# A change to a kernel

A Trainium2 kernel in raw Bass. Each change is traced through the code before it is run; then its result is given, and at the end why.

## The inputs

From the reference program:

~~~python
D_MODEL = 1024
BATCH = 1
SEQ = 256
DEPTH = 2
CTX_LEN = 256
GRID_W = 64
ROPE_BASE = 10000.0
EPS = 1e-6
DA_HEADS = 4
DA_DIM = 64
DA_VDIM = 2 * DA_DIM
Q_BLOCK = 128
SW_HEADS = 8
SW_KV_HEADS = 2
SW_GROUP = SW_HEADS // SW_KV_HEADS
SW_DIM = 64
WINDOW = 128
RT_HEADS = 4
RT_KDIM = 64
RT_VDIM = 128
RT_CHUNK = 128
BRANCH_W = 512
N_BRANCH = 3
SPLIT_SIZES = (
    DA_HEADS * 2 * DA_DIM, DA_HEADS * 2 * DA_DIM, DA_HEADS * DA_VDIM,
    SW_HEADS * SW_DIM, SW_KV_HEADS * SW_DIM, SW_KV_HEADS * SW_DIM,
    RT_HEADS * RT_KDIM, RT_HEADS * RT_KDIM, RT_HEADS * RT_VDIM,
    RT_HEADS * RT_VDIM,
    N_BRANCH * D_MODEL,
)
D_IN = sum(SPLIT_SIZES)
N_EXPERTS = 16
N_GROUPS = 4
EXPERTS_PER_GROUP = N_EXPERTS // N_GROUPS
TOP_K = 2
D_EXPERT = 512
kernel_name = "hybrid_diffusion_trunk_diffattn_swa_retnet_groupmoe"
_drawn_inputs = setup_inputs
def setup_inputs(seed: int = 0) -> dict:
    key = jax.random.key(seed)
    ks = jax.random.split(key, 24)
    nrm = lambda k, shape, s: jax.random.normal(k, shape, jnp.float32) * s
    L, D, E, F = DEPTH, D_MODEL, N_EXPERTS, D_EXPERT
    gamma_logit = jnp.log(2.0 ** (5.0 + jnp.arange(RT_HEADS, dtype=jnp.float32)) - 1.0)
    return {
        "x": nrm(ks[0], (BATCH, SEQ, D), 1.0),
        "c": nrm(ks[1], (BATCH, D), 1.0),
        "ctx": nrm(ks[2], (BATCH, CTX_LEN, D), 1.0),
        "c_ctx": nrm(ks[3], (D,), 1.0),
        "w_ada": nrm(ks[4], (L, D, 6 * D), 0.5 * D ** -0.5),
        "b_ada": nrm(ks[5], (L, 6 * D), 0.01),
        "norm_mix_g": 1.0 + nrm(ks[6], (L, D), 0.05),
        "norm_ffn_g": 1.0 + nrm(ks[7], (L, D), 0.05),
        "w_in": nrm(ks[8], (L, D, D_IN), D ** -0.5),
        "diff_lambda": nrm(ks[9], (L, 4, DA_DIM), 0.1),
        "diff_subln_g": 1.0 + nrm(ks[10], (L, DA_VDIM), 0.05),
        "swa_sink": nrm(ks[11], (L, SW_HEADS), 0.5),
        "ret_decay": gamma_logit + nrm(ks[12], (L, 2, RT_HEADS), 0.1),
        "ret_gn_g": 1.0 + nrm(ks[13], (L, RT_HEADS * RT_VDIM), 0.05),
        "w_branch": nrm(ks[14], (L, N_BRANCH, BRANCH_W, D), BRANCH_W ** -0.5),
        "w_out": nrm(ks[15], (L, D, D), D ** -0.5),
        "router_w": nrm(ks[16], (D, E), D ** -0.5),
        "router_b": nrm(ks[17], (E,), 0.01),
        "w_exp_gate": nrm(ks[18], (L, E, D, F), D ** -0.5),
        "w_exp_up": nrm(ks[19], (L, E, D, F), D ** -0.5),
        "w_exp_down": nrm(ks[20], (L, E, F, D), F ** -0.5),
        "final_g": 1.0 + nrm(ks[21], (D,), 0.05),
    }
def setup_inputs(seed=0):
    import zlib
    import numpy as np
    out = dict(_drawn_inputs(seed))
    spreads = {}
    factors = {'swa_sink': 8.0}
    for name, (base, spread) in spreads.items():
        noise = np.random.default_rng([zlib.crc32(name.encode()), seed]).standard_normal(out[name].shape)
        drawn = base * np.exp(spread * noise) if base else spread * noise
        out[name] = jnp.asarray(drawn.astype(out[name].dtype))
    for name, factor in factors.items():
        out[name] = (out[name] * factor).astype(out[name].dtype)
    return out
~~~

## The kernel

This version passes the check below. Parts that the changes do not touch are left out, as marked.

~~~python
import math
from contextlib import ExitStack
import numpy as np
import concourse.bass as bass
from concourse import mybir
ALU = mybir.AluOpType
ACT = mybir.ActivationFunctionType
AX = mybir.AxisListType
F32 = mybir.dt.float32
BF16 = mybir.dt.bfloat16
I32 = mybir.dt.int32
P = 128
D = 1024
KD = D // P
SEQ = 256
CTX = 256
TOK = CTX + SEQ
NT = TOK // P
XT = CTX // P
DEPTH = 2
GRID_W = 64
EPS = 1e-6
HD = 64
SCALE = HD ** -0.5
DA_H, SW_H, SW_KV, RT_H = 4, 8, 2, 4
WINDOW = P
BW = 512
KB = BW // P
EXPERTS = 16
GROUPS = 4
FE = 512
KF = FE // P
COLS = 256
RING = 6
TILE = KD * COLS
CAPS = ((P,) * 4 + (96,) * 6 + (64,) * 6, (64,) * EXPERTS)
RUN = ((0, 1, 10, 2, 4, 11, 3, 12, 5, 6, 7, 8, 9, 13, 14, 15), tuple(range(EXPERTS)))
FIXED = 2
WAYS = ((3, 3, 2), (3, 3, 3))
CHIP = (2, EXPERTS)
MARK_IN = 4
LISTS = (1, 2)
# ... lines 43 to 48 stand in the diff
    [0, 512, 512, 512, 512, 128, 128, 256, 256, 512, 512]))
W_IN_TILES = GATES // COLS
IN_ORDER = (tuple(range(CV // COLS, CG // COLS)) + tuple(range(CQ // COLS, CV // COLS)) + tuple(range(CG // COLS, W_IN_TILES))
            + tuple(range(BQ // COLS, CQ // COLS)) + tuple(range(BQ // COLS)))
ADA_GROUPS = 3
ADA_TILES = ADA_GROUPS * KD
ADA_W = MODS * P // ADA_GROUPS
DIRECT = 8
C_ID, C_COS, C_SIN, C_TRI, C_ONE, C_TOK, C_MUP, C_MLO, C_E, C_PRI, C_TIE, C_NUM, C_END = (int(v) for v in np.cumsum(
    [0, P, SEQ, SEQ, P, P, 2 * NT, P, P, EXPERTS, EXPERTS, EXPERTS, P]))
TAB = 384
def shape_constants():
    q = HD // 4
    inv = np.float32(10000.0) ** (-np.arange(q, dtype=np.float32) / np.float32(q))
    t = np.arange(SEQ)
    rows, cols = (t // GRID_W).astype(np.float32), (t % GRID_W).astype(np.float32)
    ang = np.concatenate([rows[:, None] * inv, cols[:, None] * inv], axis=-1).astype(np.float32)
    d = np.arange(P) % HD
    cos, sin = np.cos(ang)[:, d % 32].T, np.sin(ang)[:, d % 32].T
    sin = np.where((d < 32)[:, None], -sin, sin)
    c = np.zeros((P, C_END), np.float32)
    i = np.arange(P)
    c[:, C_ID:C_ID + P] = np.eye(P)
    c[:, C_COS:C_COS + SEQ] = cos
    c[:, C_SIN:C_SIN + SEQ] = sin
    c[:, C_TRI:C_TRI + P] = i[:, None] < i[None, :]
# ... lines 75 to 96 left out
def token_pieces(cap):
    pieces, at, col = [], 0, 0
    while at < cap:
        w = max(n for n in (32, 64, P) if n <= cap - at)
# ... lines 101 to 103 left out
def stores(cap):
    return sum(n for _, _, n, _ in token_pieces(cap))
def weight_tiles():
# ... lines 107 to 119 left out
    for l in range(DEPTH):
        ada = iter(range(DIRECT if l == 0 else 0, ADA_TILES))
        for n, j in enumerate(IN_ORDER):
            add(("in", l, j))
            if l == 0:
                for _ in range(ada_after(n) - ada_after(n - 1)):
# ... lines 126 to 152 left out
class Moe:
    def __init__(self, sem, name):
        self.gate = sem(name + "_gate_ready")
        self.up = sem(name + "_up_ready")
        self.rowsT = sem(name + "_rows_turned")
# ... lines 158 to 160 left out
        self.rowsT_kept = sem(name + "_rows_kept")
# ... lines 162 to 171 left out
class More:
    def __init__(self, sem, name):
# ... lines 174 to 177 left out
        self.rowsT = sem(name + "_rows_turned")
# ... lines 179 to 187 left out
def trunk(nc, x, c, ctx, c_ctx, w_ada, b_ada, norm_mix_g, norm_ffn_g, w_in, diff_lambda, diff_subln_g,
# ... lines 189 to 192 left out
    ada_v = w_ada.rearrange("l (k p) (g c) -> l g k p c", p=P, g=ADA_GROUPS)
# ... lines 194 to 205 left out
    with ExitStack() as stack:
# ... lines 207 to 261 left out
        arena = sb("arena", ARENA)
        def region(at, n):
            assert at + n <= ARENA
            return arena[:, at:at + n]
        def chunks(at, k, n=TOK):
            return region(at, k * n).rearrange("p (k t) -> p k t", k=k)
        cqT, ckT, cv, cg = chunks(2048, 2), chunks(3072, 2), chunks(4096, NT, BW), chunks(0, NT, BW)
        aqT, akT, av = chunks(6144, 4), chunks(8192, 4), chunks(10240, NT, BW)
        bqT, bkT, bv = chunks(12288, 4), chunks(14336, 2), chunks(15360, NT, P)
        prob = chunks(15872, 2, 1024)
        probT = region(17920, 1024)
        o_tok = [chunks(0, NT, BW), None, chunks(18944, NT, BW)]
        bk_raw = region(20992, TOK)
        rope_tmp = chunks(23040, 2, SEQ)
        fin_tmp = [region(14848, BW), None, region(23552, BW)]
        oT = [chunks(12288, KB), chunks(20992, KB), chunks(2048, KB)]
        yT = [region((4096 if m < 4 else 16896) + TOK * m, TOK) for m in range(KD)]
        sig = chunks(23040, 2, TOK)
        diag = chunks(1280, NT, P)
        junk = region(14336, 512).bitcast(BF16)
        ret_c = region(15872, 8 * TAB).rearrange("p (a u) -> p a u", a=4)
        ret_t = chunks(18944, 2, 2 * TAB)
        lam_in = region(0, DEPTH * 4 * HD)
        lam_t = region(512, DEPTH * 2 * HD)
        rows_in = chunks(1024, 2, P)
        mod_at = ((13824, 24064, 24576), (24064, 24576, 14336))
# ... lines 288 to 294 stand in the diff
        f_tok = ret_flat[:, D:3 * D].rearrange("p (t d) -> p t d", t=NT - XT)
        ffn_row = chunks(6144, 4, D)
        ffn_rows = (((ffn_row[:, 0, :], ffn_row[:, 2, :]), (ffn_row[:, 1, :], ffn_row[:, 3, :])),
                    (None, (region(6144, D), region(7168, D))))
        h_tok = chunks(10240, NT, D)
        junk2 = region(17920, 512).bitcast(BF16)
        big = lambda at: [region(at, 2 * TILE)]
        more_sets = (([big(20992), [hT_flat]], [big(3072), [region(16384, TILE), ret_flat[:, 0:TILE]]], [big(7168)]),
                     ([[res_flat[:, 0:TILE], ret_flat[:, 0:TILE]], [hT_flat]], [big(8192), big(3072)], [big(20992), big(14336)]))
        rows_e, rowsT_of = region(0, D), (chunks(1024, KD, P), chunks(1024, KD, MORE))
        y_bufs = ((region(2048, D), region(11264, D)), (region(2048, 512), region(2560, 512)))
        mix_tmp = region(2048, D)
        y_tok = [region(at + 2 * D * (t % 2), 2 * D).rearrange("p (c d) -> p c d", c=2)
                 for at in (20992, 3072) for t in range(2)]
        more_y = (region(7168, 512), region(2048, 512))
        silu_of, hid_of = (region(14336, FE), region(1536, FE // 2)), (region(14848, FE), region(1792, FE // 2))
        hidT_of = (chunks(15360, KF, P), chunks(19456, KF // 2, P))
        rows_at = (chunks(14848, NT, P), chunks(1792, NT - XT, MORE))
        marks_of = (chunks(15872, NT, P), chunks(19712, NT - XT, P))
        marksT_of = ((chunks(18944, NT, P), chunks(18944 + NT * P, NT, P)), (chunks(19968, NT - XT, P),))
        g2_halves = (chunks(19968, 2, 512), chunks(20224, 1, 512))
        ident = cst[:, C_ID:C_ID + P]
        cosT, sinT = cst[:, C_COS:C_COS + SEQ], cst[:, C_SIN:C_SIN + SEQ]
        below, every = tri_ones[:, 0:P], tri_ones[:, P:2 * P]
        tok_parts = tri_ones[:, 2 * P:2 * P + 2 * NT].rearrange("p (t a) -> p t a", a=2)
        slot_num = cst[:, C_NUM:C_NUM + P]
# ... lines 321 to 325 left out
        ps = stack.enter_context(nc.psum_tensor("ps", [P, 8, 512], F32))
# ... lines 327 to 332 left out
        rows_zeroed, mods_row = sem("rows_zeroed"), sem("mods_row_ready")
# ... lines 334 to 337 left out
        mods_a = sem("mods_a_ready")
# ... lines 339 to 357 left out
        placed, dest_ready, count_ready = sem("places_ready"), sem("dest_ready"), sem("count_ready")
# ... lines 359 to 366 left out
        moe = Moe(sem, "moe")
        more = [More(sem, f"more{l}") for l in range(DEPTH)]
        more_added, dve_step, pool_step = sem("more_results_added"), sem("dve_step"), sem("pool_step")
# ... lines 370 to 427 left out
        def mixer_plan(l):
# ... lines 429 to 435 left out
            def job(i, ahead=()):
                wt, form, _, width, _, tok, _ = jobs[l][i]
# ... lines 438 to 474 left out
            for n, wt in enumerate(IN_ORDER):
# ... lines 476 to 486 left out
                if l == 0:
                    for _ in range(ada_after(n) - ada_after(n - 1)):
                        add(0.858, "ada", 0, next(ada))
                    for g in range(1, ADA_GROUPS):
# ... lines 491 to 541 left out
            return plan + [entry for _, entry in steps]
# ... lines 543 to 584 left out
        def cap_of(l, i):
            return CAPS[l][RUN[l][i]]
# ... lines 587 to 594 left out
        def stored(l, i):
            return 16 * (sum(stores(cap_of(m, n)) for m in range(l) for n in range(i % 2, EXPERTS, 2) if not on_chip(m, n))
                         + sum(stores(cap_of(l, n)) for n in range(i % 2, i + 1, 2) if not on_chip(l, n)))
# ... lines 598 to 600 left out
        rows_by = [2 if max(c) > 64 else 1 for c in CAPS]
        def y_of(l, i):
            return y_bufs[l][i % 2]
        def kept_by_dve(l, i):
            own = lambda m, n: (2 - first_tile(m) // XT) * on_chip(m, n) or cap_of(m, n) > 64
# ... lines 606 to 609 left out
        def results_kept(eng, l, i):
            if not on_chip(l, i):
                eng.wait_ge(moe.y_act, kept_by_act(l, i))
            if on_chip(l, i) or cap_of(l, i) > 64:
# ... lines 614 to 627 left out
        def in_slot_before(l, s):
            return [key for key, (at, _, _) in zip(order, slots) if at == s and key[1] <= l + (key[0] == "ada")
# ... lines 630 to 638 left out
        def _(sp):
# ... lines 640 to 650 left out
            def load(n):
                s, _, last = slots[n]
# ... lines 653 to 680 left out
            for l in range(DEPTH):
# ... lines 682 to 728 left out
                if l == 0:
# ... lines 730 to 732 left out
                    sp.wait_ge(moe.rowsT, EXPERTS * l + 1)
# ... lines 734 to 767 left out
                sp.wait_ge(count_ready, l + 1)
# ... lines 769 to 804 left out
        def _(pe):
# ... lines 806 to 810 left out
            def ada_tile(l, j):
                g, k = divmod(j, KD)
                n = place[("ada", l, j)]
                if k == 0 and ADA_GROUPS * l + g > 0:
                    pe.wait_ge(mods_row, ADA_GROUPS * l + g)
                if k == 0 and g == 1:
                    pe.wait_ge(mods_a, l + 1)
# ... lines 818 to 822 left out
            def mods_turn(l):
                pe.wait_ge(mods_row, ADA_GROUPS * l + 1)
                for q in range(4):
                    last = pe.transpose(ps[:, 7, P * q:P * (q + 1)], mod_rows(l, 0)[:, 0, P * q:P * (q + 1)], ident)
# ... lines 827 to 829 left out
            pe.transpose(ps[:, 0, 0:2 * KD], rows_in[0:2 * KD, 0, :], ident[0:2 * KD, 0:2 * KD]).then_inc(cols_turned, 1)
# ... lines 831 to 833 left out
            for l in range(DEPTH):
# ... lines 835 to 908 left out
                def turn(i):
# ... lines 910 to 918 left out
                    if kind == "b":
                        pe.wait_ge(divided, of_kind(l, i, "ab"))
                        for j in range(2):
                            for k in range(nk):
                                last = pe.transpose(ps[:, 4 + j, P * k:P * (k + 1)],
                                                    prob[:, g % 2, 512 * j + P * k:512 * j + P * (k + 1)], ident)
                    else:
                        pe.wait_ge(divided, of_kind(l, i, "ab"))
                        for k in range(nk):
                            hb, kb = divmod(k, nk // 2)
                            last = pe.transpose(ps[:, 4 + hb, P * kb:P * (kb + 1)],
                                                prob[:, g % 2, P * k:P * (k + 1)], ident)
# ... lines 931 to 969 left out
                def turn_o(b, j):
# ... lines 971 to 978 left out
                    for t in range(t0, NT):
                        last = pe.transpose(ps[:, bank, P * t:P * (t + 1)], o_tok[b][:, t, P * j:P * (j + 1)], ident)
# ... lines 981 to 1012 left out
                for what, *at in plans[l]:
# ... lines 1014 to 1017 left out
                    elif what == "sum":
                        sum_tile(*at)
                    elif what == "cols":
                        pe.wait_ge(proj_dve, 6)
                        pe.wait_ge(param_in, 16 * PARAMS)
                        pe.transpose(ps[:, 6, 0:NCOL], rows_in[0:NCOL, 1, :], ident[0:NCOL, 0:NCOL]).then_inc(cols_turned, 1)
                    elif what == "unit":
                        unit(*at)
                    elif what == "turn_o":
                        turn_o(*at)
                    elif what == "gate":
                        gate(*at)
                    elif what == "branch":
                        branch(*at)
                    elif what == "ada":
                        ada_tile(*at)
                    elif what == "mods_turn":
                        mods_turn(*at)
                def turn_h2(t):
                    pe.wait_ge(h2_ready, before(nq, l) + t - t0 + 1)
                    for half in range(2):
                        u = 2 * (t - t0) + half
                        if u >= 4:
                            v = 2 * before(nq, l) + u - 4
                            pe.wait_ge(h2_act if v % 2 else h2_dve, v // 2 + 1)
                        for k in range(4):
# ... lines 1044 to 1049 stand in the diff
                    product(ps[0:EXPERTS, 6, P * (t - t0):P * (t - t0 + 1)],
                            [(rw[:, k, :], hT[:, k, P * t:P * (t + 1)]) for k in range(KD)]).then_inc(logits, 1)
                pe.wait_ge(y_acc, GB * (l + 1))
                n_out = place[("out", l, 0)]
                for t in range(t0, NT):
                    for half in range(2):
                        v = 2 * before(nq, l) + 2 * (t - t0) + half
                        if v >= 2:
                            pe.wait_ge(x_mixed, v - 1)
                        for quarter in range(2):
                            if t == t0:
                                arrived(pe, n_out + 2 * half + quarter)
                            w = kview(n_out + 2 * half + quarter)
                            last = product(ps[:, 4 + half, COLS * quarter:COLS * (quarter + 1)],
                                           [(yT[k][:, P * t:P * (t + 1)], w[:, k, :]) for k in range(KD)])
                        last.then_inc(wo_ready, 1)
                    if t > t0:
                        turn_h2(t - 1)
                    if t > t0 + 1:
                        router(t - 2)
                router(NT - 2)
                turn_h2(NT - 1)
                router(NT - 1)
                pe.wait_ge(scored, l + 1)
                for n in range(nq[l]):
# ... lines 1075 to 1080 stand in the diff
                            [(below, assign[:, t, :])] + [(every, assign[:, s, :]) for s in range(t)])
                product(ps[:, 5, 64:64 + EXPERTS], [(every, assign[:, s, :]) for s in range(nq[l])])\
                    .then_inc(placed, 1)
                def first_rows(k):
                    wid, cap = max(CAPS[l]), cap_of(l, 0)
                    return product(ps[:, 2 + wid * k // 512, wid * k % 512:wid * k % 512 + cap],
                                   [(h_tok[:, t0 + t, P * k:P * (k + 1)], rows_at[l][:, t, 0:cap])
                                    for t in range(nq[l])])
                pe.wait_ge(moe.marked, 2 * l + 1 + sum(CHIP[:l]))
                for k in range(KD // 2):
                    first_rows(k)
                pe.wait_ge(moe.marked, 2 * l + 2 + sum(CHIP[:l]))
                product(ps[:, 4, 0:2], [(next_slots[:, t, :], tok_parts[:, t0 + t, :]) for t in range(nq[l])])\
                    .then_inc(next_listed, 1)
# ... lines 1095 to 1104 stand in the diff
                                            rows_e[at:at + wid, P * j:P * (j + 1)], ident[at:at + wid, at:at + wid])
                    return last
                def gate_or_up(to, w, pieces):
                    bank, first_col = to[l]
                    for at, wid, n, col in pieces:
                        cols, col = FE // n, first_col + col
                        for j in range(KD):
                            for i in range(n):
                                last = pe.matmul(ps[wid * i:wid * (i + 1), bank, col:col + cols],
                                                 rowsT_of[l][:, j, at:at + wid],
                                                 w[j][:, cols * i:cols * (i + 1)], start=(j == 0), stop=(j == KD - 1))
                    return last
                def turn_hidden(pieces):
                    cols = sum(FE // n for _, _, n, _ in pieces)
                    for c in range(0, cols, P):
                        last = pe.transpose(ps[:, HID_AT[l], c:c + P], hid_of[l][:, c:c + P], ident)
                    return last
                def down(w, pieces):
                    for p, (at, wid, n, col) in enumerate(pieces):
                        cols = min(512, D // n)
                        for half in range(2 if n == 1 else 1):
                            for j in range(KF):
                                block, side = col // P + j % (KF // n), j // (KF // n)
                                for i in range(n):
                                    last = pe.matmul(ps[wid * i:wid * (i + 1), Y_AT[l] + p + half, 0:cols],
# ... lines 1130 to 1133 left out
                def turn_marks(i):
# ... lines 1135 to 1140 left out
                    for t in range(nq[l]):
                        last = pe.transpose(ps[:, bank, at + P * t:at + P * (t + 1)], marks_of[l][:, t, :], ident)
# ... lines 1143 to 1152 left out
                            last.then_inc(moe.summed, 1)
                def rows_of_expert(i):
                    wid = max(CAPS[l])
                    pe.wait_ge(moe.rows, gathers(l, i))
                    turn_rows(wid, wid * (i - 1) if i <= LISTS[l] else 0).then_inc(moe.rowsT, 1)
                def hidden_of_expert(i):
                    pe.wait_ge(moe.hid, EXPERTS * l + i + 1)
                    if i > 0 and on_chip(l, i - 1) and MARK_AT[l][0] == HID_AT[l]:
                        pe.wait_ge(moe.turned_kept, nth_on_chip(l, i - 1))
                    turn_hidden(token_pieces(cap_of(l, i))).then_inc(moe.hidT, 1)
                def down_of_expert(i):
                    pe.wait_ge(moe.hidT_kept, EXPERTS * l + i + 1)
                    pe.wait_ge(expert_in[i % WAYS[l][2]][2], weights_in(l, i, 2))
                    if i > 0:
                        results_kept(pe, l, i - 1)
                    down(blocks(expert_parts(l, i, 2)), token_pieces(cap_of(l, i))).then_inc(moe.down, 1)
                turned_at = marks_at(l, 1)
                for i in range(EXPERTS):
                    pieces = token_pieces(cap_of(l, i))
                    pe.wait_ge(moe.rowsT_kept, EXPERTS * before(rows_by, l) + rows_by[l] * (i + 1))
                    if i > 0 and UP_AT[l][0] == GATE_AT[l][0]:
                        pe.wait_ge(moe.hid, EXPERTS * l + i)
                    elif EXPERTS * l + i > 0:
                        pe.wait_ge(moe.silu, EXPERTS * l + i)
                    pe.wait_ge(expert_in[i % WAYS[l][0]][0], weights_in(l, i, 0))
# ... lines 1178 to 1183 stand in the diff
                        pe.wait_ge(moe.silu, EXPERTS * l + i + 1)
                    pe.wait_ge(expert_in[i % WAYS[l][1]][1], weights_in(l, i, 1))
                    gate_or_up(UP_AT, blocks(expert_parts(l, i, 1)), pieces).then_inc(moe.up, 1)
                    if i + 1 < EXPERTS:
                        rows_of_expert(i + 1)
                    if i in turned_at:
                        turn_marks(turned_at[i])
                    if i > 0:
                        down_of_expert(i - 1)
                hidden_of_expert(EXPERTS - 1)
                if CHIP[l] == EXPERTS:
                    sum_results(EXPERTS - 2)
                    turn_marks(EXPERTS - 1)
                down_of_expert(EXPERTS - 1)
                if CHIP[l] == EXPERTS:
                    sum_results(EXPERTS - 1)
                largest = pe.value_load(count_i[0:1, 0:1], min_val=0, max_val=TOK)
                with pe.If(largest > MORE):
                    m = more[l]
                    rounds = P * nq[l] // MORE
                    pieces = token_pieces(MORE)
                    results_kept(pe, l, EXPERTS - 1)
                    pe.nop().then_inc(m.go, 1)
                    with pe.Fori(0, EXPERTS) as s:
                        with pe.Fori(1, rounds) as r:
                            k = s * (rounds - 1) + r
                            pe.wait_ge(m.rows, k * 16)
                            turn_rows(P).then_inc(m.rowsT, 1)
# ... lines 1212 to 1222 left out
        def store_mods(act, l):
            act.wait_ge(mods_row, ADA_GROUPS * (l + 1))
# ... lines 1225 to 1229 left out
        def _(act):
# ... lines 1231 to 1263 left out
            for l in range(DEPTH):
# ... lines 1265 to 1271 left out
                def keep_in(t):
                    cnd = t // XT
                    act.wait_ge(mods_a, l + 1)
# ... lines 1275 to 1363 left out
                for what, *at in plans[l]:
# ... lines 1365 to 1384 left out
                    elif what == "store_mods":
# ... lines 1386 to 1388 left out
                        for cap in sorted(set(CAPS[l]) - {P}):
                            slots_of = [s for s in range(EXPERTS) if CAPS[l][s] == cap]
                            rows = y_v[slots_of[0]:slots_of[-1] + 1, cap:P, :].rearrange("e q d -> q e d")
                            act.dma_start(rows, res[cap:P, 0:1, :].broadcast_to((P - cap, len(slots_of), D)))\
# ... lines 1393 to 1423 left out
                def keep_rows(cap, wid):
                    k = 512 // wid
                    return act.activation(rowsT_of[l][:, 0:k, 0:cap],
                                          ps[:, 2, :].rearrange("p (k t) -> p k t", k=k)[:, :, 0:cap], ACT.Copy)
# ... lines 1428 to 1433 left out
                def rows_of_expert(i):
                    act.wait_ge(moe.rowsT, EXPERTS * l + i + 1)
                    keep_rows(cap_of(l, i), max(CAPS[l])).then_inc(moe.rowsT_kept, 1)
                def results_of_expert(i):
                    k, cap = EXPERTS * l + i, cap_of(l, i)
# ... lines 1439 to 1445 left out
                    for p, (at, wid, n, _) in enumerate(token_pieces(cap)):
# ... lines 1447 to 1453 left out
                rows_of_expert(0)
                for i in range(EXPERTS):
                    k, cols = EXPERTS * l + i, FE * cap_of(l, i) // P
# ... lines 1457 to 1460 left out
                    if i + 1 < EXPERTS:
                        rows_of_expert(i + 1)
# ... lines 1463 to 1470 left out
                with act.If(largest > MORE):
# ... lines 1472 to 1475 left out
                    with act.Fori(0, EXPERTS) as s:
                        with act.Fori(1, rounds) as r:
                            k = s * (rounds - 1) + r
                            act.wait_ge(m.rowsT, k)
                            keep_rows(MORE, P).then_inc(m.kept, 1)
# ... lines 1481 to 1491 left out
        def _(dve):
# ... lines 1493 to 1530 left out
            def modulation(l, g):
# ... lines 1532 to 1543 left out
                ins.then_inc(mods_row, 1)
            def keep_mods(l):
                dve.wait_ge(mods_turned, l + 1)
                dve.tensor_copy(mods[:, l, :, :].rearrange("p r (c q) -> p r c q", c=4),
                                ps[:, 7, :].rearrange("p (q c r) -> p r c q", q=4, c=4)[:, 0:2, :, :]).then_inc(mods_a, 1)
            def diagonal(l, t):
                dve.wait_ge(std_ready, roots(l, t + 1))
                step(dve.reciprocal(rstd[:, t:t + 1], rstd[:, t:t + 1]))
                dve.tensor_scalar(diag[:, t, :], ident, rstd[:, t:t + 1], None, ALU.mult).then_inc(diag_ready, 1)
# ... lines 1553 to 1559 left out
            for l in range(DEPTH):
                t0 = first_tile(l)
                lo = P * t0
                if l == 0:
# ... lines 1564 to 1567 left out
                    dve.wait_ge(mods_a, 1)
# ... lines 1569 to 1771 left out
                    dve.tensor_copy(hT[:, 0:4, P * t:P * (t + 1)],
                                    ps[:, 2 * (t - t0) % 4, :].rearrange("p (k t) -> p k t", k=4)).then_inc(h2_dve, 1)
                dve.wait_ge(g1_in, 16 * before(rows_of, l + 1))
                dve.wait_ge(y_padded, 16 * (1 + len(set(CAPS[0]) - {P})))
                for t in range(t0, NT):
                    cnd = int(t >= XT)
                    for half in range(2):
                        v = 2 * before(nq, l) + 2 * (t - t0) + half
                        cols = slice(512 * half, 512 * (half + 1))
                        if v >= 2:
                            dve.wait_ge(x_mixed, v - 1)
                        if t > t0 and half == 0:
                            dve.wait_ge(h2_ready, before(nq, l) + t - t0)
                        dve.wait_ge(wo_ready, v + 1)
                        step(dve.tensor_tensor(mix_tmp[:, cols], ps[:, 4 + half, :], g_row[:, cnd, cols], ALU.mult))
                        dve.tensor_tensor(res[:, t, cols], res[:, t, cols], mix_tmp[:, cols], ALU.add)\
                           .then_inc(x_mixed, 1)
                    if t > t0:
                        keep_h2(t - 1)
                    dve.wait_ge(std_ready, roots(l, NT + t - t0 + 1))
                    step(dve.reciprocal(rstd[:, t:t + 1], rstd[:, t:t + 1]))
                    if t == t0:
                        dve.wait_ge(ffn_in, 32 * before(rows_of, l + 1))
                    step(dve.scalar_tensor_tensor(out=mix_tmp, in0=res[:, t, :], scalar=rstd[:, t:t + 1],
                                                  in1=ffn_rows[l][cnd][0], op0=ALU.mult, op1=ALU.mult))
                    by_row = lambda a: a.rearrange("p (q k) -> p q k", k=KD)
# ... lines 1798 to 1803 stand in the diff
                wide_e = (P, n, EXPERTS)
                dve.wait_ge(scores_turned, l + 1)
                turned = ps[:, 5, 0:EXPERTS * n].rearrange("p (t e) -> p t e", e=EXPERTS)
                dve.tensor_copy(flat(score), turned)
                step(dve.tensor_tensor(flat(biased), turned, bc(rbias[:, :].unsqueeze(1), *wide_e), ALU.add))
                b4 = grp(biased)
                p6 = pairs[:, 0:n, :].rearrange("p t (g e) -> p t g e", g=GROUPS)
                at = 0
                for d in (1, 2, 3):
                    step(dve.tensor_tensor(p6[:, :, :, at:at + 4 - d], b4[:, :, :, 0:4 - d], b4[:, :, :, d:4], ALU.add))
                    at += 4 - d
                step(dve.tensor_reduce(flat(gsum), p6, AX.X, ALU.max))
                first_of(dve, step, bc, flat(gsum), flat(gsel), flat(gtmp), top[:, 0:n, :], pri[:, EXPERTS - GROUPS:EXPERTS], n, GROUPS)
                sel = bc(flat(gsel).unsqueeze(3), P, n, GROUPS, 4)
                step(dve.tensor_tensor(grp(masked), b4, sel, ALU.mult))
                step(dve.tensor_scalar(flat(gtmp), flat(gsel), -NEG, NEG, ALU.mult, ALU.add))
                step(dve.tensor_tensor(grp(masked), grp(masked), bc(flat(gtmp).unsqueeze(3), P, n, GROUPS, 4), ALU.add))
                first_of(dve, step, bc, flat(masked), flat(first), flat(rt_a), top[:, 0:n, :], pri, n, EXPERTS)
                step(dve.scalar_tensor_tensor(out=flat(masked), in0=flat(first), scalar=4 * NEG, in1=flat(masked),
                                              op0=ALU.mult, op1=ALU.add))
                first_of(dve, step, bc, flat(masked), flat(second), flat(rt_a), top[:, 0:n, :], pri, n, EXPERTS)
                dve.tensor_tensor(flat(assign), flat(first), flat(second), ALU.add).then_inc(assigned, 1)
                dve.wait_ge(placed, l + 1)
                ranks = ps[:, 5, 0:EXPERTS * n].rearrange("p (t e) -> p t e", e=EXPERTS)
                slot_of = flat(masked)
                step(dve.scalar_tensor_tensor(out=slot_of, in0=ranks, scalar=1.0, in1=flat(assign), op0=ALU.add, op1=ALU.mult))
                lists, cap = LISTS[l], cap_of(l, 0)
                dve.tensor_tensor(rows_at[l][:, 0:n, 0:cap], bc(slot_num[:, 0:cap].unsqueeze(1), P, n, cap),
                                  bc(slot_of[:, :, 0:1], P, n, cap), ALU.is_equal).then_inc(moe.marked, 1)
                cap = cap_of(l, 1)
                dve.tensor_tensor(next_slots[:, 0:n, :].rearrange("p t (a q) -> p t a q", a=lists),
                                  bc(slot_num[:, 0:cap].unsqueeze(1).unsqueeze(1), P, n, lists, cap),
                                  bc(slot_of[:, :, 1:1 + lists].unsqueeze(3), P, n, lists, cap), ALU.is_equal).then_inc(moe.marked, 1)
                dve.wait_ge(next_listed, l + 1)
                step(dve.tensor_copy(idx1[:, :], ps[:, 4, 1:2]))
                step(dve.scalar_tensor_tensor(out=idx1[:, :], in0=ps[:, 4, 0:1], scalar=16.0, in1=idx1[:, :],
                                              op0=ALU.mult, op1=ALU.add))
                dve.tensor_copy(idx1_i[:, :], idx1[:, :]).then_inc(next_idx, 1)
                counts, place_of = ps[:, 5, 64:64 + EXPERTS], e_num
                if len(set(CAPS[l])) > 1:
                    place_of, pair = rank, (P, EXPERTS, EXPERTS)
                    step(dve.scalar_tensor_tensor(out=by_rank[:, :], in0=counts, scalar=float(EXPERTS), in1=tie,
                                                  op0=ALU.mult, op1=ALU.add))
                    step(dve.tensor_tensor(versus, bc(by_rank[:, :].unsqueeze(1), *pair), bc(by_rank[:, :].unsqueeze(2), *pair),
                                           ALU.is_gt))
                    step(dve.tensor_reduce(rank[:, :], versus, AX.X, ALU.add))
                step(dve.scalar_tensor_tensor(out=flat(rt_b), in0=ps[:, 5, 0:EXPERTS * n].rearrange(
                    "p (t e) -> p t e", e=EXPERTS), scalar=float(EXPERTS), in1=bc(place_of[:, :].unsqueeze(1), *wide_e),
                    op0=ALU.mult, op1=ALU.add))
                for j, chosen in ((0, first), (1, second)):
# ... lines 1854 to 1859 stand in the diff
                    step(dve.tensor_reduce(by_rank[:, :], versus, AX.X, ALU.add))
                    dve.tensor_copy(order_i[:, :], by_rank[:, :]).then_inc(order_ready, 1)
                    dve.wait_ge(order_ready, 1)
                    step(dve.tensor_copy(by_rank[:, :], counts))
                    for cap in sorted(set(CAPS[l]) - {MORE}):
                        inside = sum(c >= cap for c in CAPS[l])
                        step(dve.tensor_scalar(versus[:, 0, :], rank[:, :], float(inside), -32.0, ALU.is_lt, ALU.mult))
                        step(dve.tensor_tensor(by_rank[:, :], by_rank[:, :], versus[:, 0, :], ALU.add))
                    counts = by_rank[:, :]
                step(dve.tensor_reduce(top[:, 0, 0:1], counts, AX.X, ALU.max))
                dve.tensor_copy(count_i[:, :], top[:, 0, 0:1]).then_inc(count_ready, 1)
                if CHIP[l]:
                    weight_of = flat(biased)
                    dve.wait_ge(count_ready, l + 1)
                    step(dve.tensor_tensor(flat(rt_a), flat(score), flat(assign), ALU.mult))
                    step(dve.tensor_reduce(top[:, 0:n, :], flat(rt_a), AX.X, ALU.add))
                    step(dve.reciprocal(top[:, 0:n, :], top[:, 0:n, :]))
                    step(dve.tensor_tensor(weight_of, flat(rt_a), bc(top[:, 0:n, :], P, n, EXPERTS), ALU.mult))
                def choose_weights():
                    on = by_rank[:, :]
                    step(dve.tensor_scalar(on, rank[:, :], EXPERTS - CHIP[l] - 0.5, None, ALU.is_gt))
                    step(dve.scalar_tensor_tensor(out=flat(rt_b), in0=slot_of, scalar=64.5,
                                                  in1=bc(on.unsqueeze(1), P, n, EXPERTS), op0=ALU.is_lt, op1=ALU.mult))
                    step(dve.tensor_scalar(flat(rt_b), flat(rt_b), -1.0, 1.0, ALU.mult, ALU.add))
                    step(dve.tensor_tensor(flat(rt_b), flat(rt_b), weight_of, ALU.mult))
                    for j, chosen in ((0, first), (1, second)):
                        step(dve.tensor_tensor(flat(rt_a), flat(rt_b), flat(chosen), ALU.mult))
                        step(dve.tensor_reduce(wsel[:, 0:n, j:j + 1], flat(rt_a), AX.X, ALU.add))
                def of_rank(i):
                    on = by_rank[:, :]
                    step(dve.tensor_scalar(on, rank[:, :], float(RUN[l][i]), None, ALU.is_equal))
                    for j, values in ((0, slot_of), (1, weight_of)):
                        step(dve.tensor_tensor(flat(rt_a), values, bc(on.unsqueeze(1), P, n, EXPERTS), ALU.mult))
                        step(dve.tensor_reduce(gsum[:, 0:n, j:j + 1], flat(rt_a), AX.X, ALU.add))
                    return gsum[:, 0:n, 0:1], gsum[:, 0:n, 1:2]
                def mark_slots(i):
                    own_slot, own_weight = (slot_of[:, :, i:i + 1], weight_of[:, :, i:i + 1]) if CHIP[l] == EXPERTS else of_rank(i)
                    if nth_on_chip(l, i) > 1:
                        dve.wait_ge(moe.turned, nth_on_chip(l, i) - 1)
                    for t in range(n):
                        ins = dve.tensor_scalar(marks_of[l][:, t, :].rearrange("p (a q) -> p a q", a=2),
# ... lines 1901 to 1908 stand in the diff
                                           ps[:, HID_AT[l], 0:P * blocks].rearrange("p (c t) -> p c t", c=blocks))
# ... lines 1910 to 1920 stand in the diff
                def results_of_expert(i):
                    k, cap = EXPERTS * l + i, cap_of(l, i)
                    if on_chip(l, i):
                        dve.wait_ge(g2_in, 16 * (6 if l == 0 else 8))
                        dve.wait_ge(moe.down, k + 1)
                        if CHIP[l] < EXPERTS:
                            dve.wait_ge(moe.y[i % 2], stored(l, i))
                        for cnd in range(2 - t0 // XT):
                            dve.tensor_tensor(y_of(l, i)[:, 512 * cnd:512 * (cnd + 1)], ps[:, Y_AT[l], :], g2_halves[l][:, cnd, :],
                                              ALU.mult).then_inc(moe.y_dve, 1)
                    elif cap > 64:
                        cols = 512 if cap == P else D // 4
                        dve.wait_ge(moe.down, k + 1)
                        if k > 1:
# ... lines 1935 to 1941 stand in the diff
                        hidden_of_expert(i - 1)
                    dve.wait_ge(moe.silu, k + 1)
                    dve.wait_ge(moe.up, k + 1)
                    multiply_hidden(cols).then_inc(moe.hid, 1)
                    if i + 1 < EXPERTS:
                        rows_of_expert(i + 1)
                    if CHIP[l] < EXPERTS and i == MARK_IN - 1:
                        choose_weights()
                    if i in marked_at:
                        mark_slots(marked_at[i])
                    if i > 0:
                        results_of_expert(i - 1)
                hidden_of_expert(EXPERTS - 1)
                results_of_expert(EXPERTS - 1)
                largest = dve.value_load(count_i[0:1, 0:1], min_val=0, max_val=TOK)
                with dve.If(largest > MORE):
                    m = more[l]
                    rounds = P * nq[l] // MORE
                    if CHIP[l] < EXPERTS:
                        all_stored(dve, l)
                    with dve.Fori(0, EXPERTS) as s:
                        with dve.Fori(1, rounds) as r:
                            k = s * (rounds - 1) + r
                            dve.wait_ge(m.rowsT, k)
                            keep_rows(MORE).then_inc(m.kept, 1)
# ... lines 1967 to 2000 left out
        def _(pool):
# ... lines 2002 to 2011 left out
            def gather(idx, cap, done):
                pool.indirect_dma_start(out=rows_e[0:cap, :], out_offset=None, in_=h_d,
                                        in_offset=bass.IndirectOffsetOnAxis(ap=idx[0:cap, 0:1], axis=0)).then_inc(done, 16)
# ... lines 2015 to 2024 left out
            for l in range(DEPTH):
# ... lines 2026 to 2028 left out
                gather(idx1_i, LISTS[l] * cap_of(l, 1), moe.rows)
# ... lines 2030 to 2039 left out
                for i in range(1 + LISTS[l], EXPERTS):
                    pool.wait_ge(moe.rowsT, EXPERTS * l + i)
                    pool.sem_inc(pool_step, 1)
                    s = RUN[l][i]
                    gather(idx_all[:, s:s + 1], cap_of(l, i), moe.rows)
                pool.wait_ge(count_ready, l + 1)
# ... lines 2046 to 2093 left out
~~~

## The check

Each version is built for the chip and then run in the instruction-level simulator with its race detector on. The run must end, and the outputs must be finite and agree with the reference within bounds. A version can fail by a data race, a semaphore race, a deadlock, NaN or inf, wrong values, a read of memory that it has not written, or a refusal by the build. The simulator fills memory that was never written with NaN and refuses most reads of bytes that still belong to an earlier tile.

## Change 1, to the kernel above

~~~diff
--- before.py
+++ after.py
@@ -43,6 +43,7 @@
 GATE_AT, UP_AT, HID_AT, Y_AT, MARK_AT = ((0, 0), (0, 0)), ((1, 0), (0, 256)), (4, 3), (5, 1), ((7, 0), (3, 256))
 SUM_BANKS = ((4, 7), (4, 5, 6, 7))
 MORE = 64
+BUSY = (24, 21)
 NEG = -1e30
 MODS = 6 * KD
 AQ, AK, AV, BQ, BK, BV, CQ, CK, CV, CG, GATES = (int(v) for v in np.cumsum(
@@ -288,7 +289,7 @@
         def mod_rows(l, g, n=1):
             return chunks(mod_at[l][g], n, 512)
         scoreT = region(1024, TOK)
-        versus = region(1536, EXPERTS * EXPERTS).rearrange("p (a b) -> p a b", a=EXPERTS)
+        versus = region(18432, EXPERTS * EXPERTS).rearrange("p (a b) -> p a b", a=EXPERTS)
         g_row = chunks(15872, 2, D)
         g2_row = chunks(12288, 2, D)
         fg_row = ret_flat[:, 0:D]
@@ -1044,6 +1045,9 @@
                             last = pe.transpose(ps[:, u % 4, P * k:P * (k + 1)],
                                                 h_tok[:, t, P * (4 * half + k):P * (4 * half + k + 1)], ident)
                         last.then_inc(h2_turned, 1)
+                def keep_busy(n):
+                    for _ in range(n):
+                        pe.matmul(ps[:, 7, 0:P], ident, ident, start=True, stop=True)
                 def router(t):
                     pe.wait_ge(h2_act, before(nq, l) + t - t0 + 1)
                     pe.wait_ge(h2_dve, before(nq, l) + t - t0 + 1)
@@ -1075,6 +1079,10 @@
                     last = pe.transpose(ps[:, 5, EXPERTS * n:EXPERTS * (n + 1)], scoreT[0:EXPERTS, P * n:P * (n + 1)],
                                         ident[0:EXPERTS, 0:EXPERTS])
                 last.then_inc(scores_turned, 1)
+                if l + 1 < DEPTH:
+                    pe.wait_ge(mods_row, ADA_GROUPS * (l + 2))
+                    pe.wait_ge(mods_a, l + 2)
+                keep_busy(BUSY[l])
                 pe.wait_ge(assigned, l + 1)
                 for t in range(nq[l]):
                     product(ps[:, 5, EXPERTS * t:EXPERTS * (t + 1)],
@@ -1095,10 +1103,6 @@
                 for k in range(KD // 2, KD):
                     last = first_rows(k)
                 last.then_inc(moe.rowsT, 1)
-                pe.wait_ge(count_ready, l + 1)
-                if l + 1 < DEPTH:
-                    pe.wait_ge(mods_row, ADA_GROUPS * (l + 2))
-                    pe.wait_ge(mods_a, l + 2)
                 def turn_rows(wid, at=0):
                     for j in range(KD):
                         last = pe.transpose(ps[:, 2 + wid * j // 512, wid * j % 512:wid * j % 512 + wid],
@@ -1178,6 +1182,8 @@
                     gate_or_up(GATE_AT, blocks(expert_parts(l, i, 0)), pieces).then_inc(moe.gate, 1)
                     if i > 1 and CHIP[l] == EXPERTS:
                         sum_results(i - 2)
+                    if i == 1:
+                        pe.wait_ge(count_ready, l + 1)
                     if i > 0:
                         hidden_of_expert(i - 1)
                     if UP_AT[l][0] == GATE_AT[l][0]:
@@ -1798,6 +1804,13 @@
                     dve.tensor_tensor(h_tok[:, t, :].rearrange("p (k q) -> p q k", k=KD), by_row(mix_tmp),
                                       by_row(ffn_rows[l][cnd][1]), ALU.add).then_inc(h2_ready, 1)
                 keep_h2(NT - 1)
+                def keep_rows(cap):
+                    return dve.tensor_copy(rowsT_of[l][:, 4:8, 0:cap], ps[:, 3, :].rearrange("p (k t) -> p k t", k=4)[:, :, 0:cap])
+                def rows_of_expert(i):
+                    if rows_by[l] == 1:
+                        return
+                    dve.wait_ge(moe.rowsT, EXPERTS * l + i + 1)
+                    keep_rows(cap_of(l, i)).then_inc(moe.rowsT_kept, 1)
                 n = nq[l]
                 flat = lambda a: a[:, 0:n, :]
                 grp = lambda a: a[:, 0:n, :].rearrange("p t (g e) -> p t g e", g=GROUPS)
@@ -1854,6 +1867,7 @@
                     step(dve.tensor_tensor(flat(rt_a), flat(rt_b), flat(chosen), ALU.mult))
                     step(dve.tensor_reduce(dest[:, 0:n, j:j + 1], flat(rt_a), AX.X, ALU.add))
                 dve.tensor_copy(dest_i[:, 0:2 * n], dest[:, 0:n, :].rearrange("p t j -> p (t j)")).then_inc(dest_ready, 1)
+                rows_of_expert(0)
                 if len(set(CAPS[l])) > 1:
                     step(dve.tensor_tensor(versus, bc(rank[:, :].unsqueeze(1), *pair), bc(e_num.unsqueeze(2), *pair), ALU.is_equal))
                     step(dve.tensor_tensor(versus, versus, bc(e_num.unsqueeze(1), *pair), ALU.mult))
@@ -1901,8 +1915,6 @@
                                                 bc(slot_num[:, 0:64].unsqueeze(1), P, 2, 64), own_slot[:, t, :],
                                                 own_weight[:, t, :], ALU.is_equal, ALU.mult)
                     ins.then_inc(moe.marked, 1)
-                def keep_rows(cap):
-                    return dve.tensor_copy(rowsT_of[l][:, 4:8, 0:cap], ps[:, 3, :].rearrange("p (k t) -> p k t", k=4)[:, :, 0:cap])
                 def keep_hidden(cap):
                     blocks = KF * cap // P
                     return dve.tensor_copy(hidT_of[l][:, 0:blocks, :],
@@ -1910,11 +1922,6 @@
                 def multiply_hidden(cols):
                     bank, at = UP_AT[l]
                     return dve.tensor_tensor(hid_of[l][:, 0:cols], silu_of[l][:, 0:cols], ps[:, bank, at:at + cols], ALU.mult)
-                def rows_of_expert(i):
-                    if rows_by[l] == 1:
-                        return
-                    dve.wait_ge(moe.rowsT, EXPERTS * l + i + 1)
-                    keep_rows(cap_of(l, i)).then_inc(moe.rowsT_kept, 1)
                 def hidden_of_expert(i):
                     dve.wait_ge(moe.hidT, EXPERTS * l + i + 1)
                     keep_hidden(cap_of(l, i)).then_inc(moe.hidT_kept, 1)
@@ -1935,7 +1942,6 @@
                             dve.wait_ge(moe.y[i % 2], stored(l, i - 2))
                         dve.tensor_copy(y_of(l, i)[:, 512:512 + cols], ps[:, Y_AT[l] + 1, 0:cols]).then_inc(moe.y_dve, 1)
                 marked_at = marks_at(l, 0)
-                rows_of_expert(0)
                 for i in range(EXPERTS):
                     k, cols = EXPERTS * l + i, FE * cap_of(l, i) // P
                     if i > 0:
~~~

### Trace

1. Hunks, in order.
   - `BUSY = (24, 21)` is added.
   - `versus` moves from arena 1536..1792 to 18432..18688.
   - `keep_busy(n)` adds PE matmuls of `ident` by `ident` into bank 7, columns 0:128.
   - The `mods_row`/`mods_a` waits move ahead of `keep_busy`, before `assigned`.
   - The PE wait on `count_ready` leaves the place before expert 0 and goes to `i == 1`, after the gate.
   - DVE's `keep_rows` and `rows_of_expert` are defined earlier, and `rows_of_expert(0)` now runs after `dest_ready`, before the second use of `versus`.

2. Why must `versus` move? `rowsT_of[0]` is `chunks(1024, KD, P)`, 1024..2048. DVE's half `[:, 4:8, 0:cap]` covers 1536..2048, so the old `versus` would destroy rows just kept. The new range starts where `junk2` ends (17920+512 = 18432), where `region(16384, TILE)` ends (16384+2048), and where layer 1's `big(14336)` ends. `marksT_of` and `yT[4]` begin at 18944. The mixer's `probT` (17920..18944) and `ret_c` (15872..18944) do overlap it. Their consumers precede the output projection, and DVE passes `wo_ready` before routing. Only layer 0 uses `versus`, because `CAPS[1]` has a single value. `is_gt` writes all 256 words before the first reduce, and `is_equal` rewrites them before the later multiply. No printed live buffer is hit.

3. Can the new filler touch a bank in use? `ps[:, 7, 0:P]` is 128 fp32 columns, inside one bank, and `ident` is a 128 by 128 F32 SBUF table already used by PE transposes. Both operands are legal. Near it, wo uses 4 and 5, h2 uses 0–3, the router 6, scores and ranks 5. Bank 7's printed reader in layer 0 is `keep_mods`, whose copy increments `mods_a`. With l=0, PE waits for `mods_row >= 6` and `mods_a >= 2` before 24 matmuls, so that read has ended. In layer 1 nothing more is turned there. Mixer users of bank 7 other than `mods_turn` and `keep_mods`, if any, are in left-out lines.

4. Does filler corrupt a sum? Each matmul has `start=True, stop=True`. The Trainium skill's PSUM page says that such a first matmul clears the bank's written bits on the quadrants written. No printed group is open in bank 7. `turn_marks` and `sum_results` come later on PE, whose matmuls complete in program order. The filler result has no reader.

5. Could waiting earlier for modulation deadlock? The waits now precede `placed`, which DVE needs. DVE's printed code from `scores_turned` through `assigned`, `placed`, `count_ready` and the expert loop's start calls neither `modulation` nor `keep_mods`. If these calls came after the expert loop, the old PE wait before expert 0 would already block that loop. They must therefore lie before routing, and need nothing PE issues after this wait. Closed by the order of DVE's stream.

6. Does DVE's early `rows_of_expert(0)` cycle? It needs `moe.rowsT >= 1`. PE reaches that after `marked >= 2`, the `next_listed` product and the remaining `first_rows`. Both marks are issued by DVE before `next_listed`; neither depends on `count_ready`. PE then needs `rowsT_kept >= 2`, one from ACT and one from DVE. DVE goes on to `order_ready`, which its own copy increments, then to `count_ready`. For l=1, `rows_by` is 1 and DVE returns at once.

7. What loses the old `count_ready` guard? DVE still reads counts in bank 5 until its last uses before `count_ready`. Layer 0, i=0: gate writes 0, up writes 1, `turn_rows` for expert 1 writes 2 and 3. Bank 3 was read by DVE, but `rowsT_kept >= 2` orders that. At i=1, gate writes bank 0, then the wait comes, then `hidden_of_expert(0)` in bank 4 and down in 5 and 6. Layer 1: i=0 uses 0 and 2; hidden (3), down (1) and sums (4–7) start after the wait. If marks are turned at i=0, the bank is 7 or 3, not 5.

8. Can the i=1 wait hang? Gate 1 needs `rowsT_kept >= 4` in layer 0, which DVE supplies inside its loop, after `count_ready`. In a middle trip, i=8, no such wait occurs; at i=15 likewise. The final `value_load` of `count_i` remains behind the wait.

9. DVE neighbours: the unstepped `keep_rows` follows the `dest_i` copy and precedes a stepped `versus` op. It reads bank 3 and writes 1536..2048, sharing bytes with neither. Its second write follows `rowsT >= 2`, after PE's reads for expert 0.

10. No fault follows from the printed lines. The riskiest access is `keep_busy` in bank 7, closed in layer 0 by `mods_row` and `mods_a`; mixer uses unseen leave a small doubt. Forecast: it passes.

Verdict before the run: it passes the check (chance of passing: 88 in 100).

### Result

The version passed the check. It also gave the right result on a Trainium2 chip.

## Why change 1 passed

A near version failed with a data race:

~~~text
RaceCondition: Single-core race (core 0)
WRITE(arena) without proper synchronization with prior op WRITE(arena) which is DVE instruction #608, but this WRITE is only synchronized with DVE instructions through #606.
Prior Instruction I-10327 : DVE TensorCopy wait:S[moe_rows_turned]>=1 out=[dt.float32@arena_set+1536:[[25088, 128], [1, 512]]] in=[dt.float32@ps_set+1536:[[4096, 128], [1, 512]]]  update:S[moe_rows_kept]++1
Current Instruction I-10328 : DVE TensorTensor out=[dt.float32@arena_set+1536:[[25088, 128], [1, 256]]] in=[dt.float32@rank_set:[[16, 128], [0, 16], [1, 16]], dt.float32@cst_set+1160:[[1336, 128], [1, 16], [0, 16]]] op=AluOpType.is_equal  update:S[dve_step]++1
~~~

From that version to this one:

~~~diff
--- before.py
+++ after.py
@@ -290,5 +290,5 @@
             return chunks(mod_at[l][g], n, 512)
         scoreT = region(1024, TOK)
-        versus = region(1536, EXPERTS * EXPERTS).rearrange("p (a b) -> p a b", a=EXPERTS)
+        versus = region(18432, EXPERTS * EXPERTS).rearrange("p (a b) -> p a b", a=EXPERTS)
         g_row = chunks(15872, 2, D)
         g2_row = chunks(12288, 2, D)
~~~

The place most likely to break is DVE's earlier `rows_of_expert(0)`. Its `keep_rows` fills `rowsT_of[0][:, 4:8, 0:128]`, arena 1536 to 2048, and the `is_equal` into `versus` follows at once. `keep_rows` is not wrapped in `step` and nothing on DVE waits for its end before that write. `versus = region(18432, ...)` covers 18432 to 18688, so the two writes share no byte.

The near version kept `versus` at 1536 to 1792. Its message names exactly this pair: I-10327, a TensorCopy writing 512 words from 1536, and I-10328, an `is_equal` writing 256 words from 1536, synchronized only through #606 while the copy is #608. The deciding rule comes from the message: two overlapping writes on DVE need synchronization. The VectorE page likewise refuses to treat DRAIN as a fence, though it measures reads after writes. Ordering alone would not save that layout, since `versus` could replace a quarter of expert 0's turned rows (256 of 1024 words per partition, half of DVE's part) before PE's gate and up products read them (not run).

In the kernel before the change, the old place was safe because `rows_of_expert(0)` came after the last use of `versus`.

The new place is also free during routing in the printed layout. Only layer 0 uses it, as `CAPS[1]` holds one value.

The trace in hindsight. The forecast was right. Step 2 decided it: it set `rowsT_of[0]` at 1024 to 2048, DVE's half at 1536 to 2048, and saw that the old `versus` "would destroy rows just kept". Step 9 then placed the unstepped copy beside the `versus` operation and found no shared bytes, which is the near version's pair. Steps 2, 3 and 5 rested partly on left-out mixer and modulation lines. The pass shows no simulator fault from mixer use of 18432 to 18688, from earlier bank 7 accesses, or from the earlier modulation waits. The moved `count_ready` wait likewise caused none. The separate chip run gave the right result.

To carry over. When a copy is moved ahead of scratch work on the same engine, compare the arena ranges of the copy's destination and the scratch. Overlap there needs the copy to be complete, by a wait or an explicit drain, and an end to the copied data's use before the scratch is written.
